# A change to a kernel

A Trainium2 kernel in raw Bass. Each change is traced through the code before it is run; then its result is given, and at the end why.

## The inputs

From the reference program:

~~~python
D_MODEL = 1024
BATCH = 1
SEQ = 256
DEPTH = 2
N_META = 16
BLOCK = 128
PAD = BLOCK - N_META
ROPE_THETA = 10000.0
NORM_EPS = 1e-6
MASK_VALUE = -1e30
MLA_HEADS = 8
MLA_Q_LORA = 256
MLA_KV_LORA = 128
MLA_NOPE = 64
MLA_ROPE = 32
MLA_V = 64
MLA_QK = MLA_NOPE + MLA_ROPE
SB_HEADS = 8
SB_HEAD_DIM = 64
DIFF_HEADS = 4
DIFF_HEAD_DIM = 64
DIFF_V_DIM = 2 * DIFF_HEAD_DIM
N_BRANCHES = 3
MLA_OUT = MLA_HEADS * MLA_V
SB_OUT = SB_HEADS * SB_HEAD_DIM
DIFF_QK = DIFF_HEADS * 2 * DIFF_HEAD_DIM
DIFF_OUT = DIFF_HEADS * DIFF_V_DIM
BRANCH_WIDTH = MLA_OUT + SB_OUT + DIFF_OUT
D_FF = 4 * D_MODEL
IN_SIZES = (MLA_Q_LORA, MLA_KV_LORA, MLA_ROPE,
            SB_OUT, SB_OUT, SB_OUT,
            DIFF_QK, DIFF_QK, DIFF_OUT,
            N_BRANCHES * D_MODEL)
IN_COLS = sum(IN_SIZES)
MOBA_HEAD_DIM = 128
MOBA_HEADS = D_MODEL // (2 * MOBA_HEAD_DIM)
MOBA_BLOCK = 256
MOBA_TOPK = 3
MOBA_QBLOCK = 32
GLA_DV = 128
GLA_HEADS = D_MODEL // (2 * GLA_DV)
GLA_DK = GLA_DV // 2
def setup_inputs(seed=0):
    out = dict(first_inputs(seed))
    for name, value in second_inputs(seed + 1).items():
        if name != "x":
            out[name + "_2"] = value
    return out
def setup_inputs(seed=0):
    import zlib
    import numpy as np
    out = dict(_drawn_inputs(seed))
    spreads = {}
    factors = {'mla_cq_norm_g': 8.0,
     'mla_ckv_norm_g': 6.136,
     'mla_q_norm_g': 8.0,
     'mla_k_norm_g': 7.693,
     'diff_q_norm_g': 3.447,
     'diff_k_norm_g': 3.57,
     'diff_out_norm_g': 3.11,
     'gate_b': 6.011,
     'rpe_bias_2': 10.772,
     'ev_gk_b_2': 8.0,
     'ev_norm_2': 27.923,
     'od_a_log_2': 3.989,
     'od_norm_2': 34.313}
    for name, (base, spread) in spreads.items():
        noise = np.random.default_rng([zlib.crc32(name.encode()), seed]).standard_normal(out[name].shape)
        drawn = base * np.exp(spread * noise) if base else spread * noise
        out[name] = __import__('jax').numpy.asarray(drawn.astype(out[name].dtype))
    for name, factor in factors.items():
        out[name] = (out[name] * factor).astype(out[name].dtype)
    return out
~~~

## The kernel

This version passes the check below. Parts that the changes do not touch are left out, as marked.

~~~python
import math
from contextlib import contextmanager
import numpy as np
import concourse.bass as bass
from concourse import mybir
F32 = mybir.dt.float32
ALU = mybir.AluOpType
ACT = mybir.ActivationFunctionType
AX = mybir.AxisListType.X
P = 128
D = 1024
DC = D // P
SEQ = 256
# ... lines 14 to 29 left out
CH = 64
# ... lines 31 to 49 left out
def shape_constants():
# ... lines 51 to 81 left out
    gk = np.ones((P, SEQ))
# ... lines 83 to 93 left out
def columns_of(parts):
    at, out = 0, {}
    for n, w in parts:
# ... lines 97 to 104 left out
COL_W = [("ln1_g", 16), ("mla_cq_norm_g", 4), ("mla_ckv_norm_g", 2), ("diff_out_norm_g", 2), ("gate_b", 48),
         ("ln2_g", 16), ("ada_b_2", 96), ("ln_mix_g_2", 16), ("ln_mix_b_2", 16), ("ln_ffn_g_2", 16),
         ("ln_ffn_b_2", 16), ("ev_gk_b_2", 2), ("ev_norm_2", 1), ("od_conv_w_2", 96), ("od_norm_2", 1), ("c_2", 8)]
# ... lines 108 to 111 left out
def dense_parts():
    def wide(name, index, c0, n, rows=D, step=256, r0=0):
        return [(name, index, r0, rows, c0 + s * step, step) for s in range(n)]
    parts = []
    for L in range(DEPTH):
        sb_qk, sb_v, dq, dk, dv, gate = [wide("w_in", L, c0, n) for c0, n in (
            (416, 4), (1440, 2), (1952, 2), (2464, 2), (2976, 2), (3488, 12))]
        parts += wide("w_in", L, 0, 1) + wide("w_in", L, 256, 1, step=160) + sb_qk[0:1]
        parts += wide("mla_w_uq", L, 0, 1, 256, 768) + wide("mla_w_ukv", L, 0, 1, P, 1024)
        parts += sb_qk[1:] + gate[0:1]
        parts += sb_v[0:1] + gate[1:2] + sb_v[1:2] + gate[2:4]
        parts += dq + dk + gate[4:5] + dv[0:1] + gate[5:6] + dv[1:2] + gate[6:]
        for br in range(3):
            parts += wide("w_branch", L, 0, 2, 512, 512, 512 * br)
# ... lines 126 to 132 stand in the diff
def slot_of(w):
    k, n = w.shape[0] // P, w.shape[1]
    out = np.zeros((P, WSLOT), w.dtype)
    out[:, 0:k * n] = w.reshape(k, P, n).transpose(1, 0, 2).reshape(P, k * n)
    return out
class Done:
    def __init__(self, nc, name, known):
        self.sem, self.n, self.known = nc.alloc_semaphore(name), 0, known.get(name, {})
        self.at, self.turns, self.loop = {}, {}, None
    def up(self, instruction, *what):
        instruction.then_inc(self.sem, 1)
        self.n += 1
        if what:
            self.at[what] = self.n
        return self.n
    def mark(self, *what):
        self.at[what] = self.n
    def of(self, *what):
        return self.known.get(what, 1)
# ... lines 152 to 158 left out
class Ring:
    def __init__(self, mem, depth, ready):
        self.mem, self.depth, self.ready = mem, depth, ready
    def slot(self, n, k, w):
# ... lines 163 to 165 left out
def advance(steps, n):
    for _ in range(n):
        next(steps, None)
def run(steps):
    for _ in steps:
        pass
def take_turns(parts):
    while parts:
        parts = [p for p in parts if next(p, "end") != "end"]
def build(nc, io, out_ap, known):
    te, ve, ac, po, sp = nc.tensor, nc.vector, nc.scalar, nc.gpsimd, nc.sync
# ... lines 177 to 183 left out
    X, H = sb("X", [P, DC, T], F32), sb("H", [P, DC, T], F32)
# ... lines 185 to 190 left out
    AR = sb("AR", [P, ARENA_N], F32)
    WD, WM = sb("wdense", [P, 4, WSLOT], F32), sb("wmoe", [P, 6, WSLOT], F32)
    first_loads, later_loads = nc.alloc_semaphore("first_loads"), nc.alloc_semaphore("later_loads")
    dense = Ring(WD, 4, [nc.alloc_semaphore(f"dense_landed{s}") for s in range(4)])
# ... lines 195 to 198 left out
    skew_stored, skew_loaded = nc.alloc_semaphore("skew_stored"), nc.alloc_semaphore("skew_loaded")
# ... lines 200 to 214 left out
    def area(at, *dims):
        n = int(np.prod(dims))
        assert at + n <= ARENA_N, (at, n)
        return flat(AR[:, at:at + n], n, *dims[:-1])
    def cst(name, parts=P):
        a, w = CONST_AT[name]
        return CST[0:parts, a:a + w]
    def col(name, j):
        return COLS[:, COL_AT[name][0] + j:COL_AT[name][0] + j + 1]
# ... lines 224 to 226 left out
    def ps(*what):
        return PS[:, bank_of.get(what, 0), :]
    ident, ones = cst("ident"), cst("ones")
    ONE = EPSC[:, 2:3]
    S = SEQ
    X2, H2 = X[:, :, 0:S], H[:, :, 0:S]
    T2 = [(0, P), (P, P)]
    wm_flat = WM.rearrange("p s w -> p (s w)")
    ACC = WM[:, ADA, 1280:2048].rearrange("p (s w) -> p s w", s=ADA)
    BR = area(0, 12, T)
    A0 = 12 * T
    SQX, LTMP = area(A0, DC, T), area(A0 + DC * T, 2, 64)
    WORK, CQ, KR = area(A0, 4800), area(A0 + 4800, 3, T), area(A0 + 4800 + 3 * T, 3, 32)
    A1 = A0 + 4800 + 3 * T + 96
    QTM, KTM, VTM = area(A1, 3, 8, 96), area(A1 + 2304, 3, 8, 96), area(A1 + 4608, 3, 8, 64)
    QT, KT = area(A1 + 6144, 8, T), area(A1 + 6144 + 8 * T, 8, T)
# ... lines 243 to 245 left out
    DQ, DK, DV = area(A2, 3, 8, 64), area(A2 + 1536, 3, 8, 64), area(A2 + 3072, 3, 4, 128)
    DQT, DKT = area(A2 + 4608, 4, T), area(A2 + 4608 + 4 * T, 4, T)
    ROPE_D = WM[:, ADA + 1:ADA + 3].rearrange("p s w -> p (s w)")
    A3 = A0 + 4800
    GATES = [flat(wm_flat[:, 2 * WSLOT:2 * WSLOT + 12 * T], 12 * T, 12), area(A3, 12, T)]
    MG, TM = area(A3 + 12 * T, DC, T), area(A3 + 20 * T, T)
# ... lines 252 to 254 left out
    def in_turn(*order):
        for steps, n in order:
            for _ in range(n):
                yield next(steps, None)
    def beside_sb(dq, dk, dv, rope_dq, rope_dk, gate, dqt, dkt):
# ... lines 260 to 265 stand in the diff
    PT0 = [WORK[:, 8 * SW + j * 656:8 * SW + j * 656 + T] for j in range(2)]
    PT1 = [WORK[:, 8 * SW + j * 656 + T:8 * SW + (j + 1) * 656] for j in range(2)]
    E_MIX, E_MQ, E_MK, E_MV = area(0, DC, S), area(2048, 4, S), area(3072, 4, S), area(4096, 2, 512)
# ... lines 269 to 275 stand in the diff
    skew = nc.dram_tensor("skew", (P, 4, 512), F32, kind="Internal").ap()
    O_MIX, O_GATE, O_KV, O_QC = area(0, DC, S), area(2048, 8, S), area(4096, 16, S), area(8192, 8, S)
    O_BA, O_BETA, O_GD, O_SP, O_EA = (area(10240, 2, 16), area(10272, 2, 8), area(10288, 2, 8), area(10304, 2, 8),
                                     area(10320, 8))
    O_STATE, O_SMALL = area(10328, 8, P), area(11352, 2, 32)
    O_KEEP = 11416
    O_RAW = [area(O_KEEP + j * (S + 3), S + 3) for j in range(2)]
    h_flat = H.rearrange("p a b -> p (a b)")
# ... lines 284 to 286 left out
    LN_SQ = area(0, DC, S)
    def odd_tiles(t):
        GB, BB, RW, KBG, VB, KEND, TI, TT, AM, XX = O_BUF[t]
        return AM, VB, XX, TT, RW, KEND, GB
    class At:
        def __init__(self):
            self.at = 0
        def get(self, *dims):
            self.at += int(np.prod(dims))
            return area(self.at - int(np.prod(dims)), *dims)
# ... lines 297 to 323 left out
        before = done.n
# ... lines 325 to 331 left out
    def tensor_program():
        PE, VE, AC = PES[0], VES[0], ACS[0]
        owed, turn, held = [[] for _ in range(8)], [0], []
        uses = [0]
        def reader(j):
            return (VE, AC)[j % 2]
        def mm(out, lhsT, rhs, start=True, stop=True):
            return te.matmul(out, lhsT, rhs, start=start, stop=stop, skip_group_check=True)
# ... lines 340 to 342 left out
        def bank(what, *readers):
            while turn[0] % 8 in held:
                turn[0] += 1
            b = turn[0] % 8
            turn[0] += 1
            for done, label in owed[b]:
                te.wait_ge(done.sem, done.of(*label))
            owed[b] = [(done, what) for done in readers]
            assert what not in bank_of, what
            bank_of[what] = b
            return PS[:, b, :]
        def take(k, w):
            n = uses[0]
            uses[0] += 1
            te.wait_ge(*dense.landed(n))
            return dense.slot(n, k, w)
        def used(n=None):
            dense_at[uses[0] - 1 if n is None else n] = (PES.index(PE), PE.n)
        def sum_k(out, lhs, rhs, more=True):
            for j, (a, b) in enumerate(zip(lhs, rhs)):
                m = mm(out, a, b, start=j == 0, stop=j == len(lhs) - 1)
            return m
# ... lines 365 to 367 left out
        def feature_steps(what, src, kc, width, n_slots, readers):
            for s in range(n_slots):
                n, slot = uses[0], take(kc, 256)
                for j in range(2):
                    label = what + (2 * s + j,)
                    o = bank(label, readers(2 * s + j))
                    PE.up(sum_k(o[:, 0:width], [slot[:, k, j * P:(j + 1) * P] for k in range(kc)],
                                [src[:, k, 0:width] for k in range(kc)]), *label)
                    if j == 1:
                        used(n)
                    yield
        def token_steps(what, src, kc, tiles, n_slots, readers, step=256):
            for s in range(n_slots):
                use, slot = uses[0], take(kc, step)
                for t, (t0, n) in enumerate(tiles):
                    label = what + (s, t)
                    o = bank(label, readers(t))
                    PE.up(sum_k(o[0:n, 0:step], [src[:, k, t0:t0 + n] for k in range(kc)],
                                [slot[:, k, :] for k in range(kc)]), *label)
                    if t == len(tiles) - 1:
                        used(use)
                    yield
# ... lines 390 to 420 left out
        def first_layer(L):
# ... lines 422 to 424 left out
            slot = take(DC, 256)
# ... lines 426 to 431 left out
            slot = take(DC, 160)
# ... lines 433 to 442 left out
            gate = feature_steps(("gate", L), H[:, :, lo:T], DC, T - lo, 12, lambda j: AC if j < 2 else reader(j))
# ... lines 444 to 449 left out
            slot = take(2, 768)
            te.wait_ge(VE.sem, VE.of("cq normed", L, 0))
# ... lines 452 to 457 left out
            slot = take(1, 1024)
            te.wait_ge(VE.sem, VE.of("cq normed", L, 1))
# ... lines 460 to 474 left out
            for h in range(MLA_H + 1):
# ... lines 476 to 478 left out
                if h > 0:
# ... lines 480 to 483 left out
                    te.wait_ge(VE.sem, VE.of("mla probs", L, g))
# ... lines 485 to 500 left out
            for h in range(SB_H + 1):
# ... lines 502 to 505 left out
                if h > 0:
# ... lines 507 to 510 left out
                    te.wait_ge(AC.sem, AC.of("sb probs", L, g))
# ... lines 512 to 518 left out
            for h in range(DF_H + 1):
# ... lines 520 to 524 left out
                if h > 0:
                    g = h - 1
                    ob = bank(("df out", L, g), VE)
                    te.wait_ge(VE.sem, VE.of("df probs", L, g))
# ... lines 529 to 532 left out
            for br in range(3):
# ... lines 534 to 537 left out
                if br == 2:
                    te.wait_ge(VE.sem, VE.of("o normed", L))
                for s in range(2):
                    slot = take(4, 512)
# ... lines 542 to 558 left out
            with repeat(te, PE, 4, "ff1", L) as i:
                for s in range(4):
                    te.wait_ge(dense.ready[(n0 + s) % 4], 16 * ((n0 + s) // 4 + 1) + 16 * i)
                    slot = dense.slot(n0 + s, DC, 256)
                    for j in range(2):
# ... lines 564 to 568 left out
                        PE.up(sum_k(PS[:, b, lo:T], [slot[:, k, j * P:(j + 1) * P] for k in range(DC)],
                                    [H[:, k, lo:T] for k in range(DC)]), "ff1", L, b)
                    PE.mark("ff1 used", L, s)
            for i in range(4):
                for s in range(4):
                    dense_at[n0 + 4 * i + s] = (0, PE.at[("ff1 used", L, s)] + i * PE.turns[("ff1", L)])
            uses[0] += 16
            n0 = uses[0]
            per = VE.turns_of("ff2", L)
            te.wait_ge(VE.sem, VE.of("ff1 ends", L))
            with repeat(te, PE, 4, "ff2", L) as i:
                te.wait_ge(VE.sem, VE.of("ff2 added", L) - per + per * i)
                for s in range(4):
                    te.wait_ge(dense.ready[(n0 + s) % 4], 16 * ((n0 + s) // 4 + 1) + 16 * i)
                    slot = dense.slot(n0 + s, DC, 256)
                    for j in range(2):
                        for k in range(DC):
                            m = mm(PS[:, j, lo:T], slot[:, k, j * P:(j + 1) * P], F[:, 8 * s + k, lo:T],
                                   start=s == 0 and k == 0, stop=s == 3 and k == 7)
                    PE.up(m, "ff2 used", L, s)
                    if s == 0:
                        ada_sum(PS[:, 2, 0:6], ("ff2 ada sums", L))
            for i in range(4):
                for s in range(4):
                    dense_at[n0 + 4 * i + s] = (0, PE.at[("ff2 used", L, s)] + i * PE.turns[("ff2", L)])
            uses[0] += 16
# ... lines 595 to 600 left out
        def norm_heads(what, n, scratch):
            for j in range(n):
                te.wait_ge(AC.sem, AC.of(*what, "squared", j))
                for q in range(2):
                    o = bank(what + ("sums", j, q), AC)
# ... lines 606 to 629 stand in the diff
                    o = bank(("gate rank", c), VE)
# ... lines 631 to 645 stand in the diff
                    for n in range(4):
                        r0, t = 64 * (n % 2), n // 2
# ... lines 648 to 654 stand in the diff
                        r0, t = 64 * (n % 2), n // 2
# ... lines 656 to 661 stand in the diff
                    te.wait_ge(VE.sem, VE.of("gla state", n))
                    bs = [bank(("gla s", n, r), VE) for r in range(2)]
                    for h in range(4):
                        d0 = 64 * (h % 2)
                        m = mm(bs[h % 2][:, (h // 2) * CH:(h // 2 + 1) * CH], E_STA[d0:d0 + 64, h // 2, :],
                               E_QE[d0:d0 + 64, h // 2, tok])
                        if h >= 2:
                            PE.up(m, "gla s", n, h % 2)
                    o = bank(("gla kv", n), VE)
                    for h in range(4):
                        d0 = 64 * (h % 2)
                        m = mm(o[d0:d0 + 64, (h // 2) * P:(h // 2 + 1) * P], E_KNT[r0:r0 + 64, t, h * 64:(h + 1) * 64],
                               E_GV[r0:r0 + 64, t, h * P:(h + 1) * P])
# ... lines 675 to 703 stand in the diff
            steps = feature_steps(("odd qkv",), H, DC, S, 12, lambda j: AC)
            run(steps)
            norms = norm_heads(("odd qk",), 4, [O_MIX[:, 0:4, :], O_MIX[:, 4:8, :]])
            for j, _ in enumerate(feature_steps(("odd gate",), H, DC, S, 4, lambda j: reader(j))):
                if j % 2 == 1:
                    advance(norms, 1)
            run(norms)
            slot = take(DC, 16)
            o = bank(("ba",), VE)
            for t in range(2):
                m = sum_k(o[:, 16 * t:16 * t + 16], [H[:, k, t * P:(t + 1) * P] for k in range(DC)], [slot[:, k, :] for k in range(DC)])
            PE.up(m, "ba")
            used()
            te.wait_ge(VE.sem, VE.of("odd qk normed", 3))
# ... lines 718 to 725 left out
            def prepare(t):
                GB, BB, RW, KBG, VB, KEND, TI, TT, AM, XX = O_BUF[t]
# ... lines 728 to 774 left out
            for t in range(2):
                VN, VB, KCT, TT, DT, KEND, GB = odd_tiles(t)
                for r in range(2):
                    r0 = 64 * r
                    te.wait_ge(VE.sem, VE.of("odd state", t, r))
# ... lines 780 to 797 left out
            te.wait_ge(VE.sem, VE.of("odd mix"))
            run(feature_steps(("odd out",), O_MIX, DC, S, 4, lambda j: VE))
            layer_norm("odd ln")
        def moe_layer(L):
# ... lines 802 to 827 left out
            for bk in (4, 5):
                for done, label in owed[bk]:
                    te.wait_ge(done.sem, done.of(*label))
                slot = expert(DC, 256)
# ... lines 832 to 846 left out
            slot = expert(2, D)
# ... lines 848 to 881 left out
                def of(j, k, w):
                    te.wait_ge(*ring.landed(first + j))
                    return ring.slot(first + j, k, w)
                return of
            def landed_in(first, i):
                def of(j, k, w):
                    sem, count = ring.landed(first + j)
                    te.wait_ge(sem, count + 16 * i)
                    return ring.slot(first + j, k, w)
                return of
            def pair(what, p, slots, landings, before, at):
# ... lines 893 to 895 left out
                if before:
                    te.wait_ge(AC.sem, at(AC, what + ("turned before",)))
# ... lines 898 to 977 left out
        PE, VE, AC = PES[1], VES[1], ACS[1]
# ... lines 979 to 981 left out
        PE, VE, AC = PES[2], VES[2], ACS[2]
        moe_end(1, turns)
    def vector_program():
        PE, VE, AC = PES[0], VES[0], ACS[0]
        def own():
            ve.wait_ge(VE.sem, VE.so_far())
        def copy(what, dst, src):
            ve.wait_ge(PE.sem, PE.of(*what))
            VE.up(ve.tensor_copy(dst, src), *what)
# ... lines 991 to 994 left out
        def even_steps(what, n, dst):
            for c in range(n):
                if c % 2 == 0:
                    copy(what + (c,), *dst(c, ps(*what, c)))
                yield
        def even_tokens(what, n_slots, tiles, dst):
            for s in range(n_slots):
                for t, (t0, n) in enumerate(tiles):
                    if t % 2 == 0:
                        copy(what + (s, t), *dst(s, t, ps(*what, s, t)[0:n, 0:256]))
                    yield
# ... lines 1006 to 1044 left out
        def turned(what, par):
            ve.wait_ge(PE.sem, PE.of(*what, "turned"))
# ... lines 1047 to 1050 left out
        def ada_chunks(s, turn):
            sem, count = ada_landed[s], turn
# ... lines 1053 to 1060 left out
        def first_layer(L):
# ... lines 1062 to 1070 left out
            ve.wait_ge(AC.sem, AC.of("lambda exps", L))
# ... lines 1072 to 1099 left out
                        ve.wait_ge(PE.sem, PE.of("gate", L, c))
                        VE.up(ve.tensor_scalar(gates(c)[:, 0, lo:T], ps("gate", L, c)[:, 0:T - lo], col("gate_b", 24 * L + c), None, ALU.add),
                              "gate", L, c)
# ... lines 1103 to 1221 left out
            with repeat(ve, VE, 4, "ff2", L) as i:
# ... lines 1223 to 1226 left out
                VE.mark("ff2 ada", L)
                ve.wait_ge(PE.sem, PE.of("ff2 used", L, 3) + PE.turns_of("ff2", L) * i)
# ... lines 1229 to 1231 left out
            VE.mark("ff2 ends", L)
# ... lines 1233 to 1237 left out
        def layer_norm(what, gain, shift):
            VE.mark(what, "x")
# ... lines 1240 to 1247 left out
        def norm_heads(what, fours):
            for j, (z, gain) in enumerate(fours):
                ve.wait_ge(AC.sem, AC.of(*what, "scale", j))
                sq = E_MIX[:, 4:8, :] if what == ("gla",) else O_MIX[:, 4 * (j % 2):4 * (j % 2) + 4, :]
                VE.up(ve.scalar_tensor_tensor(z, z, gain, sq, ALU.mult, ALU.mult), *what, "normed", j)
# ... lines 1253 to 1259 left out
        def even_mixer():
            modulate(0, 0)
            VE.mark("even h")
# ... lines 1263 to 1283 stand in the diff
                    own()
                    VE.up(ve.tensor_tensor(p, p, cst("mb_add"), ALU.add))
                    own()
# ... lines 1287 to 1302 stand in the diff
                    VE.up(ve.tensor_scalar(E_LG[:, c, :], ps("gate rank", c)[:, 0:S], col("ev_gk_b_2", c), None, ALU.add), "gate rank", c)
                yield
                lg, bc = E_LG.rearrange("p a b -> p (a b)"), E_BC.rearrange("p a b -> p (a b)")
# ... lines 1306 to 1318 stand in the diff
                VE.up(ve.tensor_tensor(E_KN, E_KN, E_GK, ALU.mult), "kn")
                yield
                for t in range(2):
                    copy(("knt", t), E_KNT[:, t, :], ps("knt", t)[:, 0:S])
                yield
                for h in range(4):
# ... lines 1325 to 1335 stand in the diff
                        o = E_OG.rearrange("p (a r) c -> p a r c", r=2)[:, :, r, tok]
                        ve.wait_ge(PE.sem, PE.of("gla s", n, r))
                        VE.up(ve.tensor_tensor(o, o, ps("gla s", n, r)[:, 0:2 * CH].rearrange("p (a c) -> p a c", a=2), ALU.add), "gla s", n, r)
                    own()
                    VE.up(ve.tensor_tensor(E_STA, E_STA, E_DL[:, :, n:n + 1].broadcast_to([P, 2, P]), ALU.mult))
                    own()
# ... lines 1342 to 1356 stand in the diff
        def odd_mixer():
            L = 1
            modulate(L, 0)
            VE.mark("odd h")
            for r in O_RAW:
                VE.up(ve.memset(r[:, 0:3], 0.0))
            VE.mark("raw padded")
            own()
            fours = [O_QC[:, 0:4, :], O_QC[:, 4:8, :]] + [O_KV[:, 4 * j:4 * j + 4, :] for j in range(4)]
            for j, z in enumerate(fours):
                for c in range(4 * j, 4 * j + 4):
                    r, dst = O_RAW[c % 2], z[:, c % 4, :]
                    ve.wait_ge(AC.sem, AC.of("odd qkv", c))
                    VE.up(ve.tensor_scalar(dst, r[:, 0:S], col("od_conv_w_2", c), None, ALU.mult))
                    for q in range(1, 4):
                        own()
                        VE.up(ve.scalar_tensor_tensor(dst, r[:, q:q + S], col("od_conv_w_2", 24 * q + c), dst, ALU.mult, ALU.add))
                    VE.mark("raw read", c)
                ve.wait_ge(AC.sem, AC.of("odd silu", j))
                VE.up(ve.tensor_tensor(z, z, O_MIX[:, 4 * (j % 2):4 * (j % 2) + 4, :], ALU.mult), "silu", j)
            def norms():
                for j in range(4):
# ... lines 1379 to 1381 left out
                    VE.up(ve.scalar_tensor_tensor(fours[j], fours[j], P ** -0.5 if j < 2 else 1.0,
                                                  O_MIX[:, 4 * (j % 2):4 * (j % 2) + 4, :], ALU.mult, ALU.mult), "odd qk normed", j)
            ns = norms()
            for _ in even_steps(("odd gate",), 8, lambda c, o: (O_GATE[:, c, :], o[:, 0:S])):
                advance(ns, 1)
            run(ns)
            copy(("ba",), O_BA.rearrange("p a b -> p (a b)"), ps("ba")[:, 0:32])
# ... lines 1389 to 1401 left out
            def heads(o):
                return o.rearrange("p (h c) -> p h c", h=4)
            def prepare(t):
                GB, BB, RW, KBG, VB, KEND, TI, TT, AM, XX = O_BUF[t]
# ... lines 1406 to 1447 left out
                for q in range(2):
                    hs = slice(4 * q, 4 * q + 4)
                    kp, vp = heads(ps("k turned", t, q)), heads(ps("v turned", t, q))
                    ve.wait_ge(PE.sem, PE.of("v turned", t, q))
# ... lines 1452 to 1472 left out
            for t in range(2):
                VN, VB, KCT, TT, DT, KEND, GB = odd_tiles(t)
                VE.up(ve.memset(VN, 0.0), "odd state", t, 0)
                for r in range(2):
# ... lines 1477 to 1479 left out
                    gl = GB[:, :, r0 + CH - 1:r0 + CH].broadcast_to([P, 8, P])
# ... lines 1481 to 1720 left out
        PE, VE, AC = PES[1], VES[1], ACS[1]
# ... lines 1722 to 1724 left out
        PE, VE, AC = PES[2], VES[2], ACS[2]
        moe_end(1, last_weights)
        VE.mark("finished")
    def scalar_program():
        PE, VE, AC = PES[0], VES[0], ACS[0]
        Copy, Exp, Ln, Square, Abs, Sigmoid = ACT.Copy, ACT.Exp, ACT.Ln, ACT.Square, ACT.Abs, ACT.Sigmoid
        def own():
            if AC.n:
                ac.wait_ge(AC.sem, AC.so_far())
        def act(dst, src, f, bias=0.0, scale=1.0):
            return ac.activation(dst, src, f, bias=bias, scale=scale)
        def copy(what, dst, src):
            ac.wait_ge(PE.sem, PE.of(*what))
            AC.up(act(dst, src, Copy), *what)
# ... lines 1739 to 1743 left out
        def odd_steps(what, n, dst):
            for c in range(n):
                if c % 2 == 1:
                    copy(what + (c,), *dst(c, ps(*what, c)))
                yield
# ... lines 1749 to 1752 left out
        def odd_tokens(what, n_slots, tiles, dst):
            for s in range(n_slots):
                for t, (t0, n) in enumerate(tiles):
                    if t % 2 == 1:
                        copy(what + (s, t), *dst(s, t, ps(*what, s, t)[0:n, 0:256]))
                    yield
# ... lines 1759 to 1778 left out
        def turned(what, par):
            ac.wait_ge(PE.sem, PE.of(*what, "turned"))
            AC.up(act(PT1[par], ps(*what, "rest")[:, 0:384], Copy), *what, "rest")
        def first_layer(L):
# ... lines 1783 to 1796 left out
            ac.wait_ge(VE.sem, VE.of("cq normed", L, 0))
# ... lines 1798 to 1811 left out
                        ac.wait_ge(PE.sem, PE.of("gate", L, c))
                        AC.up(act(gates(c)[:, 0, lo:T], ps("gate", L, c)[:, 0:T - lo], ACT.Identity, col("gate_b", 24 * L + c)), "gate", L, c)
# ... lines 1814 to 1850 left out
            for h in range(SB_H + 1):
                if h < SB_H:
# ... lines 1853 to 1859 left out
                    ac.wait_ge(VE.sem, VE.of("sb", L, h, "logits"))
# ... lines 1861 to 1881 left out
            for br, parts in enumerate((((0, 8),), ((8, 4), (12, 4)), ((16, 8),))):
                for c, n in parts:
                    AC.up(act(gates(c, n)[:, :, lo:T], gates(c, n)[:, :, lo:T], Sigmoid), "gates", L, br)
            ac.preload_act_table_set("natural_log_exp_and_others")
# ... lines 1886 to 1894 left out
        def layer_norm(what):
            ac.wait_ge(PE.sem, PE.of(what, "sums"))
            AC.up(act(ST[:, 0:S], ps(what, "sums")[:, 0:S], Copy, scale=1.0 / D), what, "mean")
            AC.mark(what, "sums")
# ... lines 1899 to 1904 left out
        def norm_heads(what, fours, scratch, n, whole):
            for j, z in enumerate(fours):
                sq = scratch[j % 2]
                ac.wait_ge(VE.sem, VE.of(*whole(j)))
                AC.up(act(sq, z, Square), *what, "squared", j)
                yield
                for q in range(2):
                    sums = what + ("sums", j, q)
                    ac.wait_ge(PE.sem, PE.of(*sums))
                    AC.up(act(sq[:, 2 * q:2 * q + 2, :], ps(*sums).rearrange("p (a b) -> p a b", a=2), Ln, EPSC[:, 0:1], 1.0 / n), *sums)
                yield
# ... lines 1916 to 1946 stand in the diff
                AC.up(act(E_BC, E_BC, Exp, scale=-1.0))
                own()
                AC.up(act(E_BC, E_BC, Ln, ONE), "log gate")
                yield
                ac.wait_ge(VE.sem, VE.of("gate sums"))
                last = E_BC.rearrange("p a (n c) -> p a n c", c=CH)[:, :, :, CH - 1]
                AC.up(act(E_QE, E_BC, Exp))
                AC.up(act(E_KE, E_BC, Exp, scale=-1.0))
                for a in range(2):
                    for n in range(4):
                        AC.up(act(E_KN[:, a, n * CH:(n + 1) * CH], E_BC[:, a, n * CH:(n + 1) * CH], Exp, last[:, a, n:n + 1], -1.0))
# ... lines 1958 to 1974 stand in the diff
            halves = [O_MIX[:, 0:4, :], O_MIX[:, 4:8, :]]
            for j, z in enumerate(fours):
                for c in range(4 * j, 4 * j + 4):
# ... lines 1978 to 1981 left out
                    copy(("odd qkv", c), O_RAW[c % 2][:, 3:], ps("odd qkv", c)[:, 0:S])
                ac.wait_ge(VE.sem, VE.of("raw read", 4 * j + 3))
                AC.up(act(halves[j % 2], z, Sigmoid), "odd silu", j)
            ac.preload_act_table_set("natural_log_exp_and_others")
            norms = norm_heads(("odd qk",), fours[0:4], halves, 1, lambda j: ("silu", 5) if j < 2 else ("odd qk normed", j - 2))
            for _ in odd_steps(("odd gate",), 8, lambda c, o: (O_GATE[:, c, :], o[:, 0:S])):
                advance(norms, 1)
            run(norms)
            ac.wait_ge(VE.sem, VE.of("ba"))
            AC.up(act(O_BETA, O_BA[:, :, 0:8], Sigmoid), "beta")
            ac.preload_act_table_set("natural_log_exp_and_others")
# ... lines 1993 to 1999 left out
            def heads(o):
                return o.rearrange("p (h c) -> p h c", h=4)
            def prepare(t):
                GB, BB, RW, KBG, VB, KEND, TI, TT, AM, XX = O_BUF[t]
# ... lines 2004 to 2027 left out
            ac.wait_ge(VE.sem, VE.of("odd", "normed", 1))
# ... lines 2029 to 2089 left out
        PE, VE, AC = PES[1], VES[1], ACS[1]
# ... lines 2091 to 2093 left out
        PE, VE, AC = PES[2], VES[2], ACS[2]
# ... lines 2095 to 2098 left out
    def gpsimd_program():
        PE, VE, AC = PES[0], VES[0], ACS[0]
# ... lines 2101 to 2109 left out
        po.wait_ge(VE.sem, VE.of("even rb", 2))
        po.wait_ge(AC.sem, AC.of("even rb", 3))
        po.dma_start(skew, E_RB).then_inc(skew_stored, 16)
        po.wait_ge(skew_stored, 16)
        for h in range(4):
            for o, n, c0 in ((255, P, 0), (127, 2 * P, P)):
                src = bass.AP(tensor=skew.tensor, offset=512 * h + o, ap=[[4 * 512 - 1, P], [1, n]])
                po.dma_start(E_BIAS[:, h, c0:c0 + n], src).then_inc(skew_loaded, 16)
# ... lines 2118 to 2148 left out
    def sync_program():
# ... lines 2150 to 2183 left out
        def moe_layer(L):
# ... lines 2185 to 2189 left out
            def used(label, count=0):
                sp.wait_ge(PE.sem, PE.of(*label) + count)
# ... lines 2192 to 2209 left out
            def turn(n, of, after):
                after(("gu", 0))
                fill(n, of(0, 0))
                fill(n + 1, of(0, 1))
                after(("gu", 1))
                fill(n + 2, of(1, 0))
                fill(n + 3, of(1, 1))
                after(("d", 1))
                fill(n + 4, of(2, 0))
                fill(n + 5, of(2, 1))
# ... lines 2220 to 2293 left out
~~~

## The check

Each version is built for the chip and then run in the instruction-level simulator with its race detector on. The run must end, and the outputs must be finite and agree with the reference within bounds. A version can fail by a data race, a semaphore race, a deadlock, NaN or inf, wrong values, a read of memory that it has not written, or a refusal by the build. The simulator fills memory that was never written with NaN and refuses most reads of bytes that still belong to an earlier tile. The race detector takes semaphore waits and drains, with what follows from them, as order. Queue order serves between TensorE's matmuls and transposes, except in the row-tile case below; on another engine it does not order a compute instruction's write after an earlier compute instruction's read, whatever the distance. It also counts as data races, when nothing orders them, two engines on one PSUM bank and 32-partition quadrant, reads included; two matmuls from different row tiles of one tiling mode into one bank and quadrant; and two Pool instructions in which different Q7 cores both read or both write the same 16 partitions, the cores being counted from each operand's start partition. A wait on an engine's compute instruction covers its earlier compute instructions. Most reads of SBUF or PSUM bytes last written under another tensor's name are refused, padding included.

## Change 1, to the kernel above

~~~diff
--- before.py
+++ after.py
@@ -126,7 +126,9 @@
         parts += wide("w_out", L, 0, 4) + wide("w_ff1", L, 0, 16)
         for i in range(4):
             parts += [("w_ff2", L, 1024 * s, 1024, 256 * i, 256) for s in range(4)]
-    parts += wide("ev_w_in_2", 0, 0, 12) + wide("ev_w_in_2", 0, 3072, 1, step=16) + wide("ev_w_out_2", 0, 0, 4)
+    parts += [wide("ev_w_in_2", 0, 3072, 1, step=16)[0]]
+    ev = wide("ev_w_in_2", 0, 0, 12)
+    parts += [ev[j] for j in (6, 7, 0, 1, 8, 9, 2, 3, 10, 11, 4, 5)] + wide("ev_w_out_2", 0, 0, 4)
     parts += wide("od_w_in_2", 0, 0, 16) + wide("od_w_in_2", 0, 4096, 1, step=16) + wide("od_w_out_2", 0, 0, 4)
     return parts
 DENSE = dense_parts()
@@ -260,6 +262,11 @@
         yield from in_turn((dq, 6), (dk, 6), (rope_dq, 1), (gate, 1), (dv, 1), (gate, 1), (rope_dq, 1), (dv, 1), (gate, 1),
                            (dv, 1), (rope_dq, 1), (gate, 1), (dv, 1), (rope_dk, 1), (gate, 1), (rope_dk, 1), (dv, 1), (gate, 1),
                            (dv, 1), (rope_dk, 1), (gate, 2), (dqt, 4), (gate, 2), (dkt, 4))
+    def even_order(gla, moba, heads, mq, mk, mv, gv, gg):
+        return in_turn((gla, 1), (mq, 1), (gla, 1), (mq, 2), (gla, 1), (mq, 1), (gla, 1), (gv, 1), (gla, 1), (gv, 1), (gla, 1), (gv, 2),
+                       (gla, 1), (mk, 1), (gla, 1), (mk, 1), (gla, 1), (mk, 1), (gla, 1), (mk, 1), (gla, 1), (moba, 1), (gg, 1),
+                       (gla, 1), (moba, 1), (gg, 1), (heads, 1), (gg, 1), (moba, 1), (gg, 1), (heads, 1), (moba, 1), (mv, 1),
+                       (moba, 1), (mv, 1), (heads, 1), (mv, 1), (moba, 1), (heads, 1), (mv, 1), (moba, 2))
     F, RL = area(0, 32, T), area(32 * T, 8, T)
     SQF = area(0, DC, T)
     WA = [WORK[:, SW * j:SW * (j + 1)] for j in range(8)]
@@ -269,7 +276,7 @@
     E_GQ, E_GK, E_GV, E_GG = area(5120, 2, S), area(5632, 2, S), area(6144, 2, 512), area(7168, 4, S)
     E_GL, E_RB, E_RPB, E_BIAS = area(8192, S), area(8448, 4, 512), area(10496, 4, P), area(11008, 4, 384)
     E_PB = [area(12544 + 384 * j, 384) for j in range(2)]
-    E_PT = [area(13312 + 384 * j, 384) for j in range(2)]
+    E_PT = [area(8448 + 384 * j, 384) for j in range(4)]
     E_LG, E_BC, E_KE, E_QE, E_KN = [area(14080 + 512 * j, 2, S) for j in range(5)]
     E_DL, E_KNT, E_OG = area(16640, 2, 4), area(16648, 2, S), area(17160, 4, S)
     E_ATM, E_STA = area(18184, 4, 2, CH), area(18696, 2, P)
@@ -606,24 +613,18 @@
                     PE.up(mm(o, ones, scratch[j % 2][:, 2 * q:2 * q + 2, :]), *what, "sums", j, q)
                 yield
         def even_mixer():
+            te.wait_ge(VE.sem, VE.of("even h"))
+            both = lambda j: reader(j)
+            slot = take(DC, 16)
+            o = bank(("gl",), VE)
+            PE.up(sum_k(o[0:16, 0:S], [slot[:, k, :] for k in range(DC)], [H[:, k, 0:S] for k in range(DC)]), "gl")
+            used()
+            run(feature_steps(("gq",), H, DC, S, 1, both))
+            run(feature_steps(("gk",), H, DC, S, 1, both))
             te.wait_ge(VE.sem, VE.of("even rpe"))
             for h in range(4):
                 o = bank(("even rb", h), reader(h))
                 PE.up(mm(o, E_RPB[0:32, h, :], cst("bucket_rev", 32)), "even rb", h)
-            te.wait_ge(VE.sem, VE.of("even h"))
-            both = lambda j: reader(j)
-            run(feature_steps(("mq",), H, DC, S, 2, both))
-            run(feature_steps(("mk",), H, DC, S, 2, both))
-            run(token_steps(("mv",), H, DC, T2, 2, both))
-            run(feature_steps(("gq",), H, DC, S, 1, both))
-            run(feature_steps(("gk",), H, DC, S, 1, both))
-            run(token_steps(("gv",), H, DC, T2, 2, both))
-            run(feature_steps(("gg",), H, DC, S, 2, both))
-            slot = take(DC, 16)
-            o = bank(("gl",), VE)
-            PE.up(sum_k(o[0:16, 0:S], [slot[:, k, :] for k in range(DC)], [H[:, k, 0:S] for k in range(DC)]), "gl")
-            used()
-            te.wait_ge(AC.sem, AC.of("gg", 3))
             te.wait_ge(VE.sem, VE.of("gl"))
             def gla():
                 for c in range(2):
@@ -631,15 +632,14 @@
                     PE.up(mm(o[:, 0:S], GKW[:, c * P:(c + 1) * P], E_GL[0:16, :]), "gate rank", c)
                 yield
                 yield
+                yield
                 te.wait_ge(VE.sem, VE.of("kn"))
-                yield
                 for t in range(2):
                     o = bank(("knt", t), VE)
                     for a in range(2):
                         m = transposed(o[:, a * P:(a + 1) * P], E_KN[:, a, t * P:(t + 1) * P])
                     PE.up(m, "knt", t)
                 yield
-                te.wait_ge(VE.sem, VE.of("knt", 1))
                 for h in range(4):
                     d0 = 64 * (h % 2)
                     o = bank(("gla a", h), VE)
@@ -648,7 +648,11 @@
                         tok = slice(n * CH, (n + 1) * CH)
                         m = mm(o[r0:r0 + 64, t * CH:(t + 1) * CH], E_KE[d0:d0 + 64, h // 2, tok], E_QE[d0:d0 + 64, h // 2, tok])
                     PE.up(m, "gla a", h)
-                    yield
+                    if h % 2:
+                        yield
+                te.wait_ge(VE.sem, VE.of("gv", 1, 0))
+                te.wait_ge(AC.sem, AC.of("gv", 1, 1))
+                for h in range(4):
                     te.wait_ge(VE.sem, VE.of("gla a", h))
                     bb = [bank(("gla o", h, r), reader(r)) for r in range(2)]
                     for n in range(4):
@@ -656,6 +660,9 @@
                         m = mm(bb[n % 2][:, t * CH:(t + 1) * CH], E_GV[r0:r0 + 64, t, h * P:(h + 1) * P], E_ATM[r0:r0 + 64, h, t, :])
                         if n >= 2:
                             PE.up(m, "gla o", h, n % 2)
+                    if h % 2:
+                        yield
+                te.wait_ge(VE.sem, VE.of("knt", 1))
                 for n in range(4):
                     r0, t = 64 * (n % 2), n // 2
                     tok = slice(n * CH, (n + 1) * CH)
@@ -675,29 +682,63 @@
                     PE.up(m, "gla kv", n)
                     yield
             def moba():
-                for h in range(4):
+                def logits(h):
                     o = bank(("moba", h), VE)
                     mm(o[:, 0:P], E_MQ[:, h, 0:P], E_MK[:, h, 0:P])
                     PE.up(mm(o[:, P:3 * P], E_MQ[:, h, P:S], E_MK[:, h, 0:S]), "moba", h)
-                    yield
+                def turn(h):
                     te.wait_ge(VE.sem, VE.of("moba probs", h))
                     o = bank(("moba turned", h), VE)
                     for c in range(3):
                         m = transposed(o[:, c * P:(c + 1) * P], E_PB[h % 2][:, c * P:(c + 1) * P])
                     PE.up(m, "moba turned", h)
-                    yield
+                te.wait_ge(VE.sem, VE.of("mk", 2))
+                te.wait_ge(AC.sem, AC.of("mk", 3))
+                logits(0)
+                yield
+                logits(1)
+                yield
+                turn(0)
+                yield
+                turn(1)
+                logits(2)
+                yield
+                logits(3)
+                yield
+                turn(2)
+                yield
+                turn(3)
+                yield
+                te.wait_ge(VE.sem, VE.of("mv", 1, 0))
+                te.wait_ge(AC.sem, AC.of("mv", 1, 1))
+                for h in range(4):
                     te.wait_ge(VE.sem, VE.of("moba turned", h))
                     o = bank(("moba out", h), AC)
                     v = E_MV[:, :, h * P:(h + 1) * P]
-                    pt = E_PT[h % 2]
+                    pt = E_PT[h]
                     mm(o[:, 0:2 * P], v[:, 0, :], pt[:, 0:2 * P], start=True, stop=False)
                     PE.up(mm(o[:, P:2 * P], v[:, 1, :], pt[:, 2 * P:3 * P], start=False, stop=True), "moba out", h)
-                    yield
-            take_turns([gla(), moba()])
-            run(norm_heads(("gla",), 1, [E_MIX[:, 4:8, :]]))
-            te.wait_ge(VE.sem, VE.of("even mix"))
-            te.wait_ge(AC.sem, AC.of("moba out", 3))
-            run(feature_steps(("even out",), E_MIX, DC, S, 4, lambda j: VE))
+                yield
+            run(even_order(gla(), moba(), norm_heads(("gla",), 1, [E_MIX[:, 4:8, :]]),
+                           feature_steps(("mq",), H, DC, S, 2, both), feature_steps(("mk",), H, DC, S, 2, both),
+                           token_steps(("mv",), H, DC, T2, 2, both), token_steps(("gv",), H, DC, T2, 2, both),
+                           feature_steps(("gg",), H, DC, S, 2, both)))
+            def mixed():
+                te.wait_ge(VE.sem, VE.of("even mix"))
+                for s in range(4):
+                    n, slot = uses[0], take(DC, 256)
+                    for j in range(2):
+                        c = 2 * s + j
+                        o = bank(("even out", c), VE)
+                        for k in (4, 5, 6, 7, 0, 1, 2, 3):
+                            if c == 0 and k < 4:
+                                te.wait_ge(AC.sem, AC.of("moba out", k))
+                            m = mm(o[:, 0:S], slot[:, k, j * P:(j + 1) * P], E_MIX[:, k, :], start=k == 4, stop=k == 3)
+                        PE.up(m, "even out", c)
+                        if j == 1:
+                            used(n)
+                        yield
+            run(mixed())
             layer_norm("even ln")
         def odd_mixer():
             te.wait_ge(VE.sem, VE.of("odd h"))
@@ -1263,21 +1304,15 @@
             for h in range(4):
                 VE.up(ve.tensor_scalar(E_RPB[0:32, h, :], ones[0:32, :], RPE[:, h:h + 1], None, ALU.mult))
             VE.mark("even rpe")
+            fm = lambda dst: (lambda c, o: (dst[:, c, :], o[:, 0:S]))
+            tm = lambda dst: (lambda s, t, o: (dst[:, t, 256 * s:256 * s + 256], o))
+            copy(("gl",), E_GL[0:16, :], ps("gl")[0:16, 0:S])
+            run(even_steps(("gq",), 2, fm(E_GQ)))
+            run(even_steps(("gk",), 2, fm(E_GK)))
             for h in (0, 2):
                 copy(("even rb", h), E_RB[:, h, :], ps("even rb", h))
-            fm = lambda dst: (lambda c, o: (dst[:, c, :], o[:, 0:S]))
-            tm = lambda dst: (lambda s, t, o: (dst[:, t, 256 * s:256 * s + 256], o))
-            run(even_steps(("mq",), 4, fm(E_MQ)))
-            run(even_steps(("mk",), 4, fm(E_MK)))
-            run(even_tokens(("mv",), 2, T2, tm(E_MV)))
-            run(even_steps(("gq",), 2, fm(E_GQ)))
-            run(even_steps(("gk",), 2, fm(E_GK)))
-            run(even_tokens(("gv",), 2, T2, tm(E_GV)))
-            run(even_steps(("gg",), 4, fm(E_GG)))
-            copy(("gl",), E_GL[0:16, :], ps("gl")[0:16, 0:S])
             def moba():
-                ve.wait_ge(skew_loaded, 128)
-                for h in range(4):
+                def logits(h):
                     p, s = E_PB[h % 2], 10 * (h % 2)
                     ve.wait_ge(PE.sem, PE.of("moba", h))
                     VE.up(ve.scalar_tensor_tensor(p, ps("moba", h)[:, 0:384], P ** -0.5, E_BIAS[:, h, :], ALU.mult, ALU.add), "moba", h)
@@ -1287,16 +1322,37 @@
                     for j, (o, n) in enumerate(((0, P), (P, 2 * P))):
                         VE.up(ve.tensor_reduce(ST[:, s + j:s + j + 1], p[:, o:o + n], AX, ALU.max, negate=True))
                     VE.mark("moba max", h)
+                def probs(h):
+                    p, s = E_PB[h % 2], 10 * (h % 2)
                     ve.wait_ge(AC.sem, AC.of("moba exp", h))
                     VE.up(ve.reciprocal(ST[:, s + 4:s + 6], ST[:, s + 2:s + 4]))
                     own()
                     for j, (o, n) in enumerate(((0, P), (P, 2 * P))):
                         VE.up(ve.tensor_scalar(p[:, o:o + n], p[:, o:o + n], ST[:, s + 4 + j:s + 5 + j], None, ALU.mult))
                     VE.mark("moba probs", h)
-                    yield
-                    copy(("moba turned", h), E_PT[h % 2], ps("moba turned", h)[:, 0:384])
-                    yield
-                    yield
+                def turn(h):
+                    copy(("moba turned", h), E_PT[h], ps("moba turned", h)[:, 0:384])
+                ve.wait_ge(skew_loaded, 128)
+                logits(0)
+                yield
+                probs(0)
+                logits(1)
+                yield
+                probs(1)
+                turn(0)
+                yield
+                turn(1)
+                logits(2)
+                yield
+                probs(2)
+                logits(3)
+                yield
+                probs(3)
+                turn(2)
+                yield
+                turn(3)
+                yield
+                yield
             def gla():
                 for c in range(2):
                     ve.wait_ge(PE.sem, PE.of("gate rank", c))
@@ -1306,13 +1362,13 @@
                 qe = E_QE.rearrange("p a b -> p (a b)")
                 ve.wait_ge(AC.sem, AC.of("log gate"))
                 VE.up(ve.scalar_tensor_tensor(lg, lg, 0.0, bc, ALU.min, ALU.subtract))
-                yield
                 own()
                 VE.up(ve.tensor_scalar(E_LG, E_LG, 1.0 / 16.0, None, ALU.mult))
                 own()
                 for c in range(2):
                     VE.up(ve.tensor_tensor_scan(E_BC[:, c, :], cst("gla_keep"), E_LG[:, c, :], 0.0, ALU.mult, ALU.add))
                 VE.mark("gate sums")
+                yield
                 ve.wait_ge(AC.sem, AC.of("gate exps"))
                 VE.up(ve.scalar_tensor_tensor(qe, qe, CH ** -0.5, E_GQ.rearrange("p a b -> p (a b)"), ALU.mult, ALU.mult))
                 VE.up(ve.tensor_tensor(E_KE, E_KE, E_GK, ALU.mult))
@@ -1325,11 +1381,17 @@
                     ve.wait_ge(PE.sem, PE.of("gla a", h))
                     VE.up(ve.tensor_tensor(E_ATM[:, h], ps("gla a", h)[:, 0:2 * CH].rearrange("p (t c) -> p t c", t=2),
                                            cst("gla_causalT").unsqueeze(1).broadcast_to([P, 2, CH]), ALU.mult), "gla a", h)
-                    yield
+                    if h % 2:
+                        yield
+                for h in range(4):
                     og = E_OG[:, h, :].rearrange("p (t r c) -> p t r c", t=2, r=2)
                     copy(("gla o", h, 0), og[:, :, 0, :], ps("gla o", h, 0)[:, 0:2 * CH].rearrange("p (t c) -> p t c", t=2))
+                    if h == 1:
+                        VE.up(ve.memset(E_STA, 0.0), "gla state", 0)
+                    if h % 2:
+                        yield
                 ve.wait_ge(AC.sem, AC.of("gla o", 3, 1))
-                VE.up(ve.memset(E_STA, 0.0), "gla state", 0)
+                own()
                 for n in range(4):
                     tok = slice(n * CH, (n + 1) * CH)
                     for r in range(2):
@@ -1342,15 +1404,21 @@
                     ve.wait_ge(PE.sem, PE.of("gla kv", n))
                     VE.up(ve.tensor_tensor(E_STA, E_STA, ps("gla kv", n)[:, 0:2 * P].rearrange("p (a c) -> p a c", a=2), ALU.add), "gla kv", n)
                     VE.mark("gla state", n + 1)
+                    if n == 3:
+                        VE.mark("gla out")
                     yield
-            take_turns([gla(), moba()])
-            VE.mark("gla out")
-            own()
-            norm_heads(("gla",), [(E_OG[:, 0:4, :], col("ev_norm_2", 0))])
-            ve.wait_ge(AC.sem, AC.of("even gate"))
-            VE.up(ve.tensor_tensor(E_MIX[:, 4:8, :], E_MIX[:, 4:8, :], E_GG, ALU.mult))
-            own()
-            VE.up(ve.tensor_tensor(E_MIX[:, 4:8, :], E_MIX[:, 4:8, :], E_OG, ALU.mult), "even mix")
+            def heads():
+                yield
+                norm_heads(("gla",), [(E_OG[:, 0:4, :], col("ev_norm_2", 0))])
+                yield
+                yield
+                ve.wait_ge(AC.sem, AC.of("even gate"))
+                VE.up(ve.tensor_tensor(E_MIX[:, 4:8, :], E_MIX[:, 4:8, :], E_GG, ALU.mult))
+                own()
+                VE.up(ve.tensor_tensor(E_MIX[:, 4:8, :], E_MIX[:, 4:8, :], E_OG, ALU.mult), "even mix")
+                yield
+            run(even_order(gla(), moba(), heads(), even_steps(("mq",), 4, fm(E_MQ)), even_steps(("mk",), 4, fm(E_MK)),
+                           even_tokens(("mv",), 2, T2, tm(E_MV)), even_tokens(("gv",), 2, T2, tm(E_GV)), even_steps(("gg",), 4, fm(E_GG))))
             mix_out(0, "even out")
             own()
             layer_norm("even ln", lambda c: col("ln_mix_g_2", c), lambda c: col("ln_mix_b_2", c))
@@ -1916,31 +1984,35 @@
                 own()
                 AC.up(act(sq, sq, Exp, scale=-0.5), *what, "scale", j)
         def even_mixer():
+            fm = lambda dst: (lambda c, o: (dst[:, c, :], o[:, 0:S]))
+            tm = lambda dst: (lambda s, t, o: (dst[:, t, 256 * s:256 * s + 256], o))
+            run(odd_steps(("gq",), 2, fm(E_GQ)))
+            run(odd_steps(("gk",), 2, fm(E_GK)))
             for h in (1, 3):
                 copy(("even rb", h), E_RB[:, h, :], ps("even rb", h))
-            fm = lambda dst: (lambda c, o: (dst[:, c, :], o[:, 0:S]))
-            tm = lambda dst: (lambda s, t, o: (dst[:, t, 256 * s:256 * s + 256], o))
-            run(odd_steps(("mq",), 4, fm(E_MQ)))
-            run(odd_steps(("mk",), 4, fm(E_MK)))
-            run(odd_tokens(("mv",), 2, T2, tm(E_MV)))
-            run(odd_steps(("gq",), 2, fm(E_GQ)))
-            run(odd_steps(("gk",), 2, fm(E_GK)))
-            run(odd_tokens(("gv",), 2, T2, tm(E_GV)))
-            run(odd_steps(("gg",), 4, fm(E_GG)))
             def moba():
-                for h in range(4):
+                def exps(h):
                     p, s = E_PB[h % 2], 10 * (h % 2)
                     ac.wait_ge(VE.sem, VE.of("moba max", h))
                     for j, (o, n) in enumerate(((0, P), (P, 2 * P))):
                         AC.up(ac.activation(p[:, o:o + n], p[:, o:o + n], Exp, bias=ST[:, s + j:s + j + 1], scale=1.0,
                                             accum_out=ST[:, s + 2 + j:s + 3 + j]))
                     AC.mark("moba exp", h)
-                    yield
-                    yield
+                exps(0)
+                yield
+                exps(1)
+                yield
+                yield
+                exps(2)
+                yield
+                exps(3)
+                yield
+                yield
+                yield
+                for h in range(4):
                     copy(("moba out", h), E_MIX[:, h, :], ps("moba out", h)[:, 0:S])
-                    yield
+                yield
             def gla():
-                yield
                 ac.wait_ge(VE.sem, VE.of("gate rank", 1))
                 AC.up(act(E_BC, E_LG, Abs))
                 own()
@@ -1958,17 +2030,29 @@
                 AC.up(act(E_DL, last, Exp), "gate exps")
                 yield
                 yield
+                yield
+                yield
+                yield
                 for h in range(4):
-                    yield
                     og = E_OG[:, h, :].rearrange("p (t r c) -> p t r c", t=2, r=2)
                     copy(("gla o", h, 1), og[:, :, 1, :], ps("gla o", h, 1)[:, 0:2 * CH].rearrange("p (t c) -> p t c", t=2))
+                    if h % 2:
+                        yield
                 for n in range(4):
                     yield
-            take_turns([gla(), moba()])
-            run(norm_heads(("gla",), [E_OG], [E_MIX[:, 4:8, :]], P, lambda j: ("gla out",)))
-            ac.wait_ge(VE.sem, VE.of("gla", "normed", 0))
-            AC.up(act(E_MIX[:, 4:8, :], E_GG, Sigmoid), "even gate")
-            ac.preload_act_table_set("natural_log_exp_and_others")
+            def heads():
+                norms = norm_heads(("gla",), [E_OG], [E_MIX[:, 4:8, :]], P, lambda j: ("gla out",))
+                advance(norms, 1)
+                yield
+                run(norms)
+                yield
+                ac.wait_ge(VE.sem, VE.of("gla", "normed", 0))
+                AC.up(act(E_MIX[:, 4:8, :], E_GG, Sigmoid), "even gate")
+                ac.preload_act_table_set("natural_log_exp_and_others")
+                yield
+                yield
+            run(even_order(gla(), moba(), heads(), odd_steps(("mq",), 4, fm(E_MQ)), odd_steps(("mk",), 4, fm(E_MK)),
+                           odd_tokens(("mv",), 2, T2, tm(E_MV)), odd_tokens(("gv",), 2, T2, tm(E_GV)), odd_steps(("gg",), 4, fm(E_GG))))
             layer_norm("even ln")
         def odd_mixer():
             fours = [O_QC[:, 0:4, :], O_QC[:, 4:8, :]] + [O_KV[:, 4 * j:4 * j + 4, :] for j in range(4)]
~~~

### Trace

1. Hunks, in order.
   - `dense_parts`: the 16-wide slice moves first; the twelve `ev_w_in_2` slices are reordered.
   - `even_order`: a new shared interleaving of eight generators.
   - `E_PT`: from two buffers at 13312 to four at 8448.
   - Tensor program: gl, gq and gk run first; `gla`, `moba` and `mixed` are restructured, with waits moved.
   - Vector program: the same, plus an early `E_STA` memset, an added `own()`, a moved "gla out" mark, and `heads`.
   - Scalar program: the same, with fewer or more bare yields and `heads`.

2. Weight order. `wide` gives slices 0-1 mq, 2-3 mk, 4-5 mv, 6 gq, 7 gk, 8-9 gv, 10-11 gg. The new list is gl, 6, 7, 0, 1, 8, 9, 2, 3, 10, 11, 4, 5. Takes on TensorE are gl, gq, gk, then the order of `even_order`: mq (1+2+1 = 4 steps, 2 slots), gv (1+1+2), mk (4), gg (4), mv (4). The last gg step precedes the first mv step, so gg takes 10, 11 before mv takes 4, 5. The total stays 17, and `used(n)` carries the slot's own number. The weights match.

3. Does each generator get enough turns? `gla` has 12, `moba` 8 and `heads` 4.
   - Tensor `gla`: g1 gate rank, g2 and g3 empty, g4 knt, g5-g6 "gla a", g7-g8 "gla o", g9-g12 n = 0..3.
   - Vector `gla`: g1 gate rank, g2 gate sums, g3 kn, g4 knt, g5-g6, g7-g8, g9-g12.
   - Scalar `gla`: g1 "log gate", g2 "gate exps", g3-g6 empty (five yields after the exps, the first ending g2), g7-g8 copies, g9-g12 empty.
   All end at 12, with matching labels at matching places.

4. `moba`.
   - Tensor: m1 logits 0, m2 logits 1, m3 turn 0, m4 turn 1 and logits 2, m5 logits 3, m6 turn 2, m7 turn 3, m8 outputs.
   - Vector: m1 logits 0, m2 probs 0 and logits 1, m3 probs 1 and turn 0, m4 turn 1 and logits 2, m5 probs 2 and logits 3, m6 probs 3 and turn 2, m7 turn 3.
   - Scalar: exps at m1, m2, m4, m5, copies at m8.
   No half is dropped.

5. Can these waits form a cycle? Every dependency must run to an earlier turn, or be acyclic within one.
   - g1: tensor → vector gate rank → scalar log gate. g2: vector waits for log gate; scalar then waits for gate sums. g3: vector waits for gate exps. g4: tensor waits for kn.
   - m1: tensor → vector max → scalar exp. m2 on vector waits for exp 0, from m1. m3 on tensor waits for probs 0, from m2. m4 waits for probs 1, from m3. m6 waits for probs 2, from m5; m7 for probs 3, from m6.
   - Heads: h1 on scalar waits for "gla out", marked in g12, which precedes h1; tensor sums follow; h2 scale then vector "normed"; h3 scalar sigmoid; h4 vector product.
   - `bank` waits only for the reader of an older label, and readers sit in the same turn as the producer. In the prologue gl, four gq/gk and four rb banks make nine labels; a reuse waits for vector's or scalar's copy of an older label, which depends on nothing later.
   No cycle appears.

6. `E_PT` occupies 8448 to 8448 + 1536 = 9984, inside `E_RB` (8448 to 10496) and above `E_GL` (ends 8448). Does a vector write strike bytes the skew store is still reading? `turn(0)` follows `ve.wait_ge(skew_loaded, 128)`. GpSimd issues those eight loads (8 × 16 = 128) after `po.wait_ge(skew_stored, 16)`, and the store itself followed both rb waits, scalar's rows included. The Trainium skill's DMA page says a full increment means all data landed, so the store's read is over. All names view the one tensor `AR`, so no other tensor's bytes are read.

7. The `E_PB` ring is still two deep. `logits(2)` overwrites `E_PB[0]` in m4; `turn(0)`'s copy in m3 waited for PE "moba turned" 0, after the transposes. `logits(3)` in m5 follows `turn(1)` in m4 likewise. The ST columns at s = 0 or 10 are rewritten after `moba exp` of the former head was awaited. Ordered.

8. Removed `te.wait_ge(AC.sem, AC.of("gg", 3))`: what did it cover?
   - Odd gq/gk: vector's `kn` group waits for "gate exps", after scalar's gq/gk copies, and tensor waits for kn.
   - gv: the new waits on ("gv",1,0) and ("gv",1,1); all four gv steps precede g7.
   - mq/mk: waits on ("mk",2) and ("mk",3), later than every mq copy on each engine.
   - mv: waits on ("mv",1,0) and ("mv",1,1); the last mv step precedes m8.
   Vector's own read of `E_GQ` chunk 0 needs a completion wait as well, since the Trainium skill's VectorE page says a same-engine read-after-write is not safe. Scalar waited for "gate sums", which counts past that copy, before posting "gate exps", so the relay orders it.

9. `E_STA` and `E_OG`. The memset at h == 1 carries "gla state" 0; tensor waits for it in g9. In g9 vector waits for scalar's ("gla o",3,1) and then `own()`, covering its own r = 0 copies before `o + ps`. The multiply of `E_STA` follows waits on both "gla s" groups and another `own()`. "gla out" is marked after the n = 3 update, so Square reads a finished `E_OG`.

10. `E_MIX[:, 4:8]`. Square, Ln and scale are on scalar, with tensor's sums between. Vector reads it for "normed"; scalar's sigmoid waits for that. `E_GG` even chunks: gg2's vector copy precedes "normed". Odd chunks: scalar's gg3 copy precedes "even gate", awaited by vector. The final product has an `own()`. `E_MIX[:, 0:4]` is written by the m8 copies only.

11. `mixed` starts at k = 4 and stops at k = 3, so each group clears once and covers eight chunks. It waits for "even mix" first, and for "moba out" k at c = 0; later c inherit these. Bank labels stay ("even out", c). Row-tile pairs in "gla s" and "gla o" still go to separate banks.

12. Early writes into the arena: scalar's first store is now `E_GQ` (5632 half of 5120..6144), awaiting PE gq, which follows "even h" and all ff2 reads of `F` on the TensorE queue. `E_GL` at 8192 waits for PE gl in the same way. The unprinted sync and GpSimd lines use labels that survive where shown.

13. Forecast: no fault was met. The riskiest new access is the vector write of `E_PT` over `E_RB`, closed by `ve.wait_ge(skew_loaded, 128)` behind `po.wait_ge(skew_stored, 16)`. The version is expected to pass; the residue lies in unprinted lines.

Verdict before the run: it passes the check (chance of passing: 88 in 100).

### Result

The version passed the check. It also gave the right result on a Trainium2 chip.

## Why change 1 passed

A near version failed with a data race:

~~~text
RaceCondition: Single-core race (core 0)
READ(AR) without proper synchronization with prior op WRITE(AR) which is DVE instruction #1280, but this READ is only synchronized with DVE instructions through #1278.
Prior Instruction I-8779 : DVE TensorCopy wait:S[pe_done0]>=544 out=[dt.float32@AR_set+17672:[[19608, 128], [128, 2], [1, 64]]] in=[dt.float32@PS_set+3072:[[4096, 128], [1, 128]]]  update:S[ve_done0]++1
Current Instruction I-8784 : DVE TensorTensor wait:S[pe_done0]>=549 out=[dt.float32@AR_set+17160:[[19608, 128], [512, 2], [1, 64]]] in=[dt.float32@AR_set+17160:[[19608, 128], [512, 2], [1, 64]], dt.float32@PS_set+1536:[[4096, 128], [1, 128]]] op=AluOpType.add  update:S[ve_done0]++1
~~~

From that version to this one:

~~~diff
--- before.py
+++ after.py
@@ -1392,4 +1392,5 @@
                         yield
                 ve.wait_ge(AC.sem, AC.of("gla o", 3, 1))
+                own()
                 for n in range(4):
                     tok = slice(n * CH, (n + 1) * CH)
~~~

The easiest place to break is the move of the state reset. Before the change, `VE.up(ve.memset(E_STA, 0.0), "gla state", 0)` came after all four r = 0 copies into `E_OG`. Tensor's wait on "gla state" 0 therefore covered those copies, and vector's wait on "gla s" carried that order back to vector.

The change does the memset at `h == 1`, so tensor's wait no longer covers the copies for heads 2 and 3. The wait on scalar's ("gla o", 3, 1) names a different engine's copy. The added `own()` before the n loop restores the order: it waits for vector's own semaphore up to its last increment.

The near version lacks only that `own()`. Its message names the pair. The write starts at AR 17672 = 17160 + 512, which is head 2, r = 0. The read at 17160 has pattern `[512, 2]`, so it takes heads 0 and 2. The read is covered only through DVE #1278, while the write is #1280; likely the moved memset sets that limit.

The deciding rule is the one behind the message: off TensorE, a read of bytes that an earlier compute instruction on the same engine wrote needs a wait or an explicit drain. The Trainium skill's VectorE page agrees, saying its per-op drain does not make a same-engine read-after-write safe. The near version was not run on a chip.

The trace in hindsight. The forecast was right. Step 9 decided it: it named the `own()` that covers vector's r = 0 copies before `o + ps`, though it did not say that the moved memset had removed the old cover.

Step 12 is false in "(5632 half of 5120..6144)": `E_GQ` is 5120 to 5632, scalar's first store is chunk 1 at 5376 to 5632, and 5632 to 6144 is `E_GK`. Step 5 is false in "readers sit in the same turn as the producer": tensor makes the "gla" sums in h1 and scalar reads them in h2. Those banks come round again only after h2, from m5 on, so no cycle follows. Its closing remark on the sync and GpSimd programs rested on left-out lines; the pass settles that doubt for the checker.

To carry over. When a labelled instruction that another engine waits on is moved ahead of earlier work on its queue, list which writes that wait used to cover and check that each later same-engine read of them still has a completion wait or an explicit drain before it.
